# A change to a kernel

A Trainium2 kernel in Tile. Each change is traced through the code before it is run; then its result is given, and at the end why.

## The inputs

From the reference program:

~~~python
D_MODEL = 1024
BATCH = 1
SEQ = 512
DEPTH = 1
CHUNK = 64
D_MLSTM = D_MODEL // 2
D_POOL = D_MODEL - D_MLSTM
N_HEADS = 4
HEAD_DIM = D_MLSTM // N_HEADS
CONV_WIDTH = 4
POOL_WINDOWS = (2, 4, 8, 16)
N_POOL_GROUPS = len(POOL_WINDOWS)
POOL_GROUP_DIM = D_POOL // N_POOL_GROUPS
N_EXPERT_GROUPS = 4
EXPERTS_PER_GROUP = 8
N_EXPERTS = N_EXPERT_GROUPS * EXPERTS_PER_GROUP
TOP_K = 2
D_EXPERT = D_MODEL // 2
MOE_BLOCK = 128
EPS = 1e-6
COL_U = 0
COL_V = COL_U + D_MLSTM
COL_O = COL_V + D_MLSTM
COL_I = COL_O + D_MLSTM
COL_F = COL_I + N_HEADS
COL_P = COL_F + N_HEADS
IN_COLS = COL_P + D_POOL
DEPTH_2 = 2
N_A = DEPTH_2 // 2
N_B = DEPTH_2 - N_A
CHUNK_2 = 128
D_GATE = D_MODEL
N_GROUPS = 8
GROUP_DIM = D_GATE // N_GROUPS
N_HEADS_2 = 8
HEAD_DIM_2 = 64
V_DIM = 2 * HEAD_DIM_2
QK_WIDTH = N_HEADS_2 * 2 * HEAD_DIM_2
V_WIDTH = N_HEADS_2 * V_DIM
Q_BLOCK = 128
D_FF = int(math.ceil(8 * D_MODEL / 3 / 256) * 256)
_drawn_inputs = setup_inputs
def setup_inputs(seed=0):
    out = dict(first_inputs(seed))
    for name, value in second_inputs(seed + 1).items():
        if name != "x":
            out[name + "_2"] = value
    return out
def setup_inputs(seed=0):
    import zlib
    import numpy as np
    out = dict(_drawn_inputs(seed))
    spreads = {}
    factors = {'b_igate': 200.0,
     'b_router_group': 3.08,
     'b_router_expert': 2.745,
     'b_norm_2': 3.422,
     'b_lambda_2': 5.873,
     'b_subln_2': 3.441}
    for name, (base, spread) in spreads.items():
        noise = np.random.default_rng([zlib.crc32(name.encode()), seed]).standard_normal(out[name].shape)
        drawn = base * np.exp(spread * noise) if base else spread * noise
        out[name] = jnp.asarray(drawn.astype(out[name].dtype))
    for name, factor in factors.items():
        out[name] = (out[name] * factor).astype(out[name].dtype)
    return out
~~~

## The kernel

This version passes the check below. Parts that the changes do not touch are left out, as marked.

~~~python
import math
from contextlib import ExitStack
import numpy as np
import concourse.bass as bass
import concourse.bacc as bacc
import concourse.tile as tile
from concourse import mybir
from concourse.bass_utils import run_bass_kernel_spmd
F32 = mybir.dt.float32
F32R = mybir.dt.float32r
I32 = mybir.dt.int32
AF = mybir.ActivationFunctionType
OP = mybir.AluOpType
AX = mybir.AxisListType
S = 512
D = 1024
NT = 4
DT = 8
NH = 4
NE = 32
FF = 2816
EPS = 1e-6
LAM0 = 0.8 - 0.6 * math.exp(-0.3 * 1)
NEG = -1.0e30
BIG = 1 << 20
FSL = (12, 10)
NOVER = 8
def _chunks(w, kts, c0, n=512):
    return np.concatenate([w[k * 128:(k + 1) * 128, c0:c0 + n] for k in kts], axis=1)
def _col(v):
    return np.ascontiguousarray(np.reshape(v, (-1, 128)).T)
COLS = {}
# ... lines 33 to 39 left out
NCOL = _n
SMALL = {}
# ... lines 42 to 45 left out
NSMALL = _n
# ... lines 47 to 74 left out
COFF, CARR = _consts()
def _row_consts():
    pair = np.arange(96, dtype=np.float32)
    thr = 128.0 * (1 + np.arange(96) // 32)
    return np.concatenate([pair, thr, np.arange(1, NOVER + 1)]).astype(np.float32)[None, :]
def layout(a):
    w2, w1 = [], []
    ada = a["ada_w"][0]
    names = []
    def add2(name, arr):
        names.append(("w2", len(w2), name))
        w2.append(arr)
    def add1(name, arr):
        names.append(("w1", len(w1), name))
        w1.append(arr)
# ... lines 90 to 100 left out
    def full(name, w, groups):
        for g in range(groups):
            for h in range(2):
                add2(f"{name}{g}_{h}", _chunks(w, range(4 * h, 4 * h + 4), 512 * g))
# ... lines 105 to 157 left out
class Stream:
    PAIRS = (("w0", "w1"), ("w2", "w3"), ("t0", "t1"), ("t2", "t3"))
    def __init__(self, K, order):
        self.K, self.order = K, order
        self.loaded = self.split = self.next = self.free = 0
        self.raw, self.pair, self.turn, self.rturn = {}, {}, 0, 0
        self.done = set()
        self.ahead, self.npair = 0, 2
        self.stop = self.hold = len(order)
    def fill(self):
        while self.free in self.done:
            self.done.remove(self.free)
            self.free += 1
        while self.loaded < self.stop:
            i = self.loaded
            ap, n, kind, nraw, gain = self.order[i]
            if i >= self.free + nraw:
                break
            self.rturn %= nraw
            t = self.K.sb(f"r{self.rturn}", [128, 2048])
            self.rturn += 1
            self.K.nc.sync.dma_start(t[:, :n], ap)
            self.raw[i] = t
            self.loaded += 1
    def _split(self, i):
        ap, n, kind, _, gain = self.order[i]
        K = self.K
# ... lines 185 to 201 left out
    def get(self):
        i = self.next
        self.next += 1
        self.run(i)
        return self.pair.pop(i)
    def run(self, i=-1):
        while self.split < len(self.order):
            j, kind = self.split, self.order[self.split][2]
            if j > i and (j >= self.loaded or j >= self.hold or len(self.pair) > (self.ahead if kind == "expert" else min(self.ahead, 1)) - (i < 0)):
                break
            self._split(j)
            self.split += 1
            self.fill()
        self.fill()
class Kern:
    def __init__(self, ctx, tc, ap, where):
        self.tc, self.nc, self.ap, self.where = tc, tc.nc, ap, where
        self.pool = ctx.enter_context(tc.tile_pool(name="sb", bufs=1))
        self.pp = ctx.enter_context(tc.tile_pool(name="ps", bufs=1, space=bass.MemoryType.PSUM))
        self.dr = ctx.enter_context(tc.tile_pool(name="dr", bufs=1, space=bass.MemoryType.DRAM))
        ctx.enter_context(tc.manual_schedule())
        self.uid = 0
        self.half = 0
        self.bg, self.ada_w = [], []
        self.sq = {}
    def sb(self, tag, shape, dtype=F32, bufs=1):
        self.uid += 1
        return self.pool.tile(shape, dtype, name=f"{tag}_{self.uid}", tag=tag, bufs=bufs)
    def ps(self, i):
        self.uid += 1
        return self.pp.tile([128, 2, 512], F32, name=f"p{i}_{self.uid}", tag=f"p{i}", bufs=1)
    def bank(self, i):
        self.uid += 1
        return self.pp.tile([128, 512], F32, name=f"q{i}_{self.uid}", tag=f"q{i}", bufs=1)
    def banks4(self, i=None):
        if i is None:
            i = self.half
        self.half = 1 - i
        if i == 0:
            a, b = self.ps(0), self.ps(1)
            return [a[:, 0], a[:, 1], b[:, 0], b[:, 1]]
        a = self.ps(2)
        return [a[:, 0], a[:, 1], self.bank(0), self.bank(1)]
    def mm(self, out, l, r, start, stop):
        self.nc.tensor.matmul(out, lhsT=l, rhs=r, start=start, stop=stop)
    def mm3(self, out, l, r, start, stop):
        (lh, ll), (rh, rl) = l, r
        self.mm(out, lh, rh, start, False)
        self.mm(out, lh, rl, False, False)
        self.mm(out, ll, rh, False, stop)
    def act(self, out, in_, f=AF.Copy, **kw):
        return self.nc.scalar.activation(out, in_, f, **kw)
    def tt(self, out, a, b, op):
        return self.nc.vector.tensor_tensor(out=out, in0=a, in1=b, op=op)
    def ts(self, out, a, s1, s2=None, op0=OP.mult, op1=None):
        if s2 is None:
            return self.nc.vector.tensor_scalar(out, a, s1, None, op0=op0)
        return self.nc.vector.tensor_scalar(out, a, s1, s2, op0=op0, op1=op1)
    def stt(self, out, a, s, b, op0, op1, **kw):
        return self.nc.vector.scalar_tensor_tensor(out, a, s, b, op0=op0, op1=op1, **kw)
    def tpairs(self):
        r = []
        for i in range(4):
            t = self.sb(f"t{i}", [128, 2, 2, S], F32R)
            r += [(t[:, 0, 0], t[:, 0, 1]), (t[:, 1, 0], t[:, 1, 1])]
        return r
    def slot(self, i, shape, dtype=F32):
        return self.sb(f"a{i}", shape, dtype)
    def bc(self, ap, o, n):
        return bass.AP(tensor=ap.tensor, offset=ap.offset + o, ap=[[0, 128], [1, n]])
    def const(self, name):
        o, n = COFF[name]
        return self.cst[:, o:o + n]
    def col(self, name, i=0, n=1):
        o = COLS[name] + i
        return self.cols[:, o:o + n]
    def small_w(self, name, o, n):
        o += SMALL[name]
        return self.small[:, o:o + n]
    def rsqrt(self, s, n, tag):
        y = self.sb(tag + "y", [128, n])
        t = self.sb(tag + "t", [128, n])
        ti = t.bitcast(I32)
        self.nc.vector.tensor_scalar(ti, s.bitcast(I32), 1, None, op0=OP.logical_shift_right)
        self.nc.vector.tensor_scalar(y.bitcast(I32), ti, -1.0, 1597463007.0, op0=OP.mult, op1=OP.add)
        for _ in range(3):
            self.tt(t, y, y, OP.mult)
            self.stt(t, t, -0.5, s, OP.mult, OP.mult)
            self.stt(y, t, 1.5, y, OP.add, OP.mult)
        return y
    def bcast_cols(self, out, cols, n):
        for i in range(n):
            self.nc.tensor.transpose(out[:, i * 128:(i + 1) * 128], cols[:, i:i + 1].to_broadcast([128, 128]),
                                     self.const("ident"))
    def stats_add(self, x, dt, tag="sqacc", scale=1.0):
        if dt == 0:
            self.sq[tag] = self.sb(tag, [128, S])
            self.act(self.sq[tag], x, AF.Square, scale=scale)
        else:
            t = self.sb("sqt", [128, S], bufs=2)
            self.act(t, x, AF.Square, scale=scale)
            self.tt(self.sq[tag], self.sq[tag], t, OP.add)
    def sums(self, out, tag="sqacc"):
        for t in range(NT):
            self.mm(out[:, t:t + 1], self.sq[tag][:, t * 128:(t + 1) * 128], self.const("ones")[:, :1], True, True)
    def rstd(self, bank, tag="sqacc"):
        self.sums(bank, tag)
        ms = self.sb("ms", [128, NT])
        self.ts(ms, bank[:, :NT], 1.0 / D, EPS, OP.mult, OP.add)
        return self.rsqrt(ms, NT, "rs")
    def spread(self, bank, y):
        self.bcast_cols(bank, y, NT)
        r = self.sb("rstdB", [128, S])
        self.act(r, bank)
        return r
    def stats_done(self, bank, rcol=None):
        y = self.rstd(bank)
        if rcol is not None:
            self.nc.vector.tensor_copy(rcol, y)
        return self.spread(bank, y)
    def factor(self, f, at=(10, 22), rcol=None):
        def steps():
            for _ in range(at[0]):
                yield
            y = self.rstd(self.bank(0))
            if rcol is not None:
                self.nc.vector.tensor_copy(rcol, y)
            for _ in range(at[0], at[1]):
                yield
            f["r"] = self.spread(self.bank(0), y)
        self.bg.append(steps())
    def split_scaled(self, hi, lo, x, g):
        self.act(hi, x, AF.Copy, scale=g)
        self.stt(lo, x, g, hi, OP.mult, OP.subtract)
    def split(self, hi, lo, x):
        self.act(hi, x)
        self.tt(lo, x, hi, OP.subtract)
    def step(self):
        for g in list(self.bg):
            try:
                next(g)
            except StopIteration:
                self.bg.remove(g)
    def drain(self):
        while self.bg:
            self.step()
    def group(self, specs, acts, banks, weights_stationary=True, start=True, stop=True):
        for ci, kts in enumerate(specs):
            wh, wl = self.ws.get()
            units = [(i, o) for i in range(len(kts)) for o in range(4)]
            if ci == len(specs) - 1 and stop:
                units = [(i, o) for o in range(4) for i in range(len(kts))]
            for i, o in units:
                kt = kts[i]
                st = start and ci == 0 and i == 0
                sp = stop and ci == len(specs) - 1 and i == len(kts) - 1
                if weights_stationary:
                    c = slice(i * 512 + o * 128, i * 512 + o * 128 + 128)
                    self.mm3(banks[o], (wh[:, c], wl[:, c]), acts[kt], st, sp)
                else:
                    c, r = slice(o * 128, o * 128 + 128), slice(i * 512, i * 512 + 512)
                    self.mm3(banks[o], (acts[kt][0][:, c], acts[kt][1][:, c]), (wh[:, r], wl[:, r]), st, sp)
                self.step()
    def order(self):
        o = []
        def w(name, nraw=4, gain=None):
            k, i = self.where[name]
            o.append((self.ap[k][i], 2048 if k == "w2" else 1024, "split", nraw, gain))
# ... lines 370 to 387 left out
        def full(name, gs, gain=None):
            for g in gs:
                for h in range(2):
                    w(f"{name}{g}_{h}", 2, None if gain is None else (gain, 4 * h))
        def ffn(l):
            f0 = 0
            for s, n in enumerate(FSL):
                for q in range(f0 // 2, (f0 + n) // 2):
                    for h in range(2):
                        w(f"gu{l}_{q}_{h}", 2)
                for g in range(2):
                    for k0 in range(0, n, 4):
                        w(f"dn{l}_{s}_{g}_{k0}", 2)
                f0 += n
# ... lines 402 to 418 left out
        self.xT = self.sb("xT", [128, DT, S])
        for q in range(4):
            nc.sync.dma_start(self.xT[:, 2 * q:2 * q + 2].rearrange("p a t -> p (a t)"), ap["x"][:, q * 1024:(q + 1) * 1024])
        self.ws = Stream(self, self.order())
        self.ada_n = [0, 0]
        self.ada_t = [self.sb(f"r{2 + i}", [128, 2, D]) for i in range(2)]
        self.ada_fill(2)
        self.ws.stop = 1
        self.ws.fill()
        self.ada_fill()
        self.ws.stop = self.ws.hold = self.wide
# ... lines 430 to 440 left out
    def ada_buf(self, k):
        return self.ada_t[k % 4 // 2][:, k % 2]
    def ada_fill(self, most=48):
        done, k = self.ada_n
        while k < min(most, 48, done + 4):
            self.nc.sync.dma_start(self.ada_buf(k), self.ap["w_ada"][k])
            k += 1
        self.ada_n[1] = k
    def load_late(self):
        self.nc.sync.dma_start(self.cst[:, 256:], self.ap["consts"][:, 256:])
        self.nc.sync.dma_start(self.small, self.ap["small"])
    def tmp(self):
        return self.sb("ht", [128, S], bufs=2)
    def mixer(self):
        nc = self.nc
        xT = self.xT
# ... lines 457 to 464 left out
        def scales(j):
            self.modulation(self.mod[:, j:j + 1])
            self.modulation(self.mod[:, 8 + j:9 + j])
            m = self.mod[:, j:j + 9:8]
            self.tt(m, m, self.cols[:, COLS["ada_b"] + j:COLS["ada_b"] + j + 9:8], OP.add)
            self.stt(A1[:, j:j + 1], self.mod[:, j:j + 1], 1.0, self.col("norm1_g", j), OP.add, OP.mult)
# ... lines 471 to 475 left out
        for j in range(DT):
            if j < 2:
                self.tt(xr[j], xT[:, j], rB, OP.mult)
            else:
                nc.gpsimd.tensor_tensor(out=xr[j], in0=xT[:, j], in1=rB, op=OP.mult)
        hl = self.tpairs()
        banks = self.banks4(0) + self.banks4(1)
        def operand(j):
            kw = dict(scale=A1[:, j:j + 1], bias=self.mod[:, 8 + j:9 + j])
            t = self.tmp()
            self.act(hl[j][0], xr[j], AF.Identity, **kw)
            self.act(t, xr[j], AF.Identity, **kw)
            return t
        w = self.ws.get()
        t = operand(0)
        self.tt(hl[0][1], t, hl[0][0], OP.subtract)
        scales(1)
        t = operand(1)
        for j in range(DT):
            wh, wl = w
            if j < 6:
                scales(j + 2)
            if j < 7:
                w = self.ws.get()
                self.tt(hl[j + 1][1], t, hl[j + 1][0], OP.subtract)
            if j < 6:
                t = operand(j + 2)
            if j == 3:
                self.load_late()
            if j == 7:
                self.ws.ahead = 1
                self.ws.run()
            for o in (4, 5, 6, 7, 0, 1, 2, 3):
                c = slice(o * 128, o * 128 + 128) if o < 4 else slice(512, 548) if o == 4 else slice(548 + (o - 5) * 128, 676 + (o - 5) * 128)
                out = banks[o][:36] if o == 4 else banks[o]
                self.mm3(out, (wh[:, c], wl[:, c]), hl[j], j == 0, j == 7)
        gs = self.sb("gs", [36, S])
        self.act(gs, banks[4][:36])
        pr = [self.slot(10 + i, [128, 2, S]) for i in range(2)]
        praw, pw = [pr[0][:, 0], pr[0][:, 1], pr[1][:, 0]], pr[1][:, 1]
        for g in range(3):
            self.act(praw[g], banks[5 + g])
        vtt = [self.slot(4 + i, [128, 2, 2, 257]) for i in range(2)]
        vT = [vtt[t // 2][:, t % 2] for t in range(NT)]
        for t in vtt:
            nc.vector.memset(t[:, :, :, 128:129], 1.0)
        uct = [self.slot(i, [128, 2, S]) for i in range(2)]
        uc = [uct[h // 2][:, h % 2] for h in range(NH)]
        plt = [self.slot(2 + i, [128, 2, S]) for i in range(2)]
        pooled = [plt[g // 2][:, g % 2] for g in range(4)]
        ct = {}
        def tap(o):
            ct[o] = self.tmp()
            self.act(ct[o], banks[o], AF.Identity, scale=self.col("conv_w", 12 + o), bias=self.col("conv_b", o))
        def taps(o):
            t = ct[o]
            for k in (2, 1, 0):
                d = 3 - k
                self.stt(t[:, d:], banks[o][:, :S - d], self.col("conv_w", 4 * k + o), t[:, d:], OP.mult, OP.add)
        def silu(o):
            self.act(uc[o], ct[o], AF.Silu)
        def pool(g, raw):
            P = nc.gpsimd
            src = raw
            for k in range(g + 1):
                dst = pw if (g - k) % 2 == 0 else pooled[g]
                d = 1 << k
                P.tensor_tensor(out=dst[:, d:], in0=src[:, d:], in1=src[:, :S - d], op=OP.add)
                P.tensor_copy(dst[:, :d], src[:, :d])
                src = dst
            ic = COFF["invc"][0] + 16 * g
            out = pooled[g]
            P.tensor_scalar(out[:, 16:], src[:, 16:], 1.0 / (2 << g), None, op0=OP.mult)
            P.tensor_tensor(out=out[:, :16], in0=src[:, :16], in1=self.cst[:, ic:ic + 16], op=OP.mult)
            P.tensor_tensor(out=out, in0=out, in1=raw, op=OP.subtract)
        def side():
            g = self.gate_rows(gs)
            tap(0)
            next(g)
            taps(0)
            tap(1)
            next(g)
            taps(1)
            next(g)
            silu(0)
            silu(1)
            tap(2)
            tap(3)
            for _ in g:
                pass
            for _ in range(17):
                yield
            taps(2)
            taps(3)
            silu(2)
            silu(3)
            for g in range(3):
                pool(g, praw[g])
        self.bg.append(side())
        vb = self.banks4(1)
        self.group(self.HALVES, hl, vb, weights_stationary=False)
        for t in range(NT):
            v = vb[t].rearrange("p (a b e) -> p a b e", a=2, b=2)
            for i in range(2):
                self.act(vT[t][:, :, 129 * i:129 * i + 128], v[:, :, i])
        wh, wl = self.ws.get()
        p3 = self.ps(0)[:, 0]
        for k in range(8):
            c = slice(k * 128, k * 128 + 128)
            self.mm3(p3, (wh[:, c], wl[:, c]), hl[k], k == 0, k == 7)
        self.act(praw[0], p3)
        pool(3, praw[0])
        self.gate_cols()
        qk = []
        for h in range(NH):
            b = self.ps((h + 1) % 2)
            self.mm(b[:, 0], self.small_w("w_q", h * 128, 128), uc[h], True, True)
            self.mm(b[:, 1], self.small_w("w_k", h * 128, 128), uc[h], True, True)
            t = self.slot(6 + h, [128, 2, S])
            self.act(t[:, 0], b[:, 0], AF.Copy, scale=128.0 ** -0.5)
            self.act(t[:, 1], b[:, 1])
            qk.append((t[:, 0], t[:, 1]))
        bp = self.sb("bp", [128, 4])
        self.tt(bp, self.col("b_pool", 0, 4), self.col("pool_scale", 0, 4), OP.mult)
        def pool_out(g):
            b = self.ps(g % 2)[:, 0]
            self.mm(b, self.small_w("w_pool", g * 128, 128), pooled[g], True, True)
            self.act(pooled[g], b, AF.Identity, scale=self.col("pool_scale", g), bias=bp[:, g:g + 1])
        for g in range(3):
            pool_out(g)
        ada = self.ada(16, 48)
        yl = [None] * 8
        so = []
        self.pooled_done = False
        self.bg.append(self.mlstm(qk, vT, uc, so, yl, ada))
        ob = self.banks4(0)
        self.group(self.HALVES, hl, ob)
        sot = self.slot(10, [128, 2, S])
        so += [sot[:, 0], sot[:, 1], self.small_w("w_q", 0, S), self.small_w("w_k", 0, S)]
        for o in range(4):
            self.act(so[o], ob[o], AF.Sigmoid)
        for i in (2, 3):
            t = self.sb(f"t{i}", [128, 2, 2, S], F32R)
            yl[2 * i], yl[2 * i + 1] = (t[:, 0, 0], t[:, 0, 1]), (t[:, 1, 0], t[:, 1, 1])
        pool_out(3)
        for g in range(4):
            self.split(*yl[4 + g], pooled[g])
            self.step()
        self.pooled_done = True
        for g in range(2):
            bk = self.banks4(0)
            self.group(([4, 5, 6, 7],), yl, bk)
            for o in range(4):
                d = 4 * g + o
                self.stt(xT[:, d], bk[o], self.mod[:, 16 + d:17 + d], xT[:, d], OP.mult, OP.add)
        self.drain()
        self.G2 = self.sb("G2", [128, 8])
        self.stt(self.G2, self.mod[:, 24:32], 1.0, self.col("norm2_g", 0, 8), OP.add, OP.mult)
        self.h2t = [self.slot(i, [128, 2, S]) for i in range(4)]
        h2 = [self.h2t[dt // 2][:, dt % 2] for dt in range(DT)]
        def logits(dt):
            self.mm(self.lT[:36], self.small_w("w_r", dt * 36, 36), h2[dt], dt == 0, dt == 7)
        def shift():
            while self.ada_n[0] < 40:
                next(ada)
                yield
            self.lT = self.ps(0)[:, 0]
            sb = self.ps(1)
            for dt in range(DT):
                self.mm(sb[:, 0, :36], self.mod[:, 32 + dt:33 + dt].to_broadcast([128, 128]), self.small_w("w_r", dt * 36, 36), dt == 0, dt == 7)
            self.tt(self.rbias, self.rbias, sb[:, 0, :36], OP.add)
            yield
            shb = self.ps(1)
            for dt in range(DT):
                nc.tensor.transpose(shb[:, dt // 4, (dt % 4) * 128:(dt % 4) * 128 + 128], self.mod[:, 32 + dt:33 + dt].to_broadcast([128, 128]),
                                    self.const("ident"))
            self.shift = self.slot(8, [128, D])
            self.act(self.shift, shb.rearrange("p a b -> p (a b)"))
            yield
            for dt in range(4):
                logits(dt)
                yield
        for g in range(2):
            bk = self.banks4(g)
            if g == 1:
                self.bg.append(shift())
            self.group(([0, 1, 2, 3],), yl, bk)
            self.drain()
            for o in range(4):
                d = 4 * g + o
                self.stt(xT[:, d], bk[o], self.mod[:, 16 + d:17 + d], xT[:, d], OP.mult, OP.add)
                self.act(h2[d], xT[:, d], AF.Copy, scale=self.G2[:, d:d + 1])
                self.stats_add(xT[:, d], d)
                if g == 1:
                    logits(d)
        self.ada_gf = ada
        self.ws.ahead, self.ws.npair = 3, 4
    def modulation(self, out):
        t = self.ada_buf(self.ada_n[0])
        self.stt(t, t, 1.0, self.crow, OP.mult, OP.mult, accum_out=out)
        self.ada_n[0] += 1
        self.ada_fill()
    def ada(self, c0, c1):
        for c in range(c0, c1):
            self.modulation(self.mod[:, c:c + 1])
            if c % 8 == 7:
                m = self.mod[:, c - 7:c + 1]
                self.tt(m, m, self.col("ada_b", c - 7, 8), OP.add)
            yield
    def gate_rows(self, gs):
        nc = self.nc
        t = self.sb("E", [4, 2, S], bufs=2)
        fg, a = t[:, 0], t[:, 1]
        b, c = self.sb("W", [4, S], bufs=2), self.sb("W", [4, S], bufs=2)
        ig = gs[0:4]
        self.ts(ig, ig, self.gb[:, 0:1], None, OP.add)
        self.act(a, gs[32:36])
        self.ts(fg, a, self.gb[:, 1:2], None, OP.add)
        self.act(a, fg, AF.Abs)
        self.act(a, a, AF.Exp, scale=-1.0)
        yield
        self.ts(b, a, 1.0, None, OP.add)
        self.act(c, b, AF.Ln)
        yield
        self.stt(a, b, -1.0, a, OP.add, OP.subtract)
        self.act(b, c, AF.Exp, scale=-1.0)
        yield
        self.tt(a, a, b, OP.mult)
# ... lines 704 to 712 left out
        self.tt(fg, b, a, OP.subtract)
        self.td = self.sb("totd", [4, NH, NT])
        self.tt(self.td, self.const("ident")[:4, :4].unsqueeze(2).to_broadcast([4, NH, NT]),
                b[:, 127::128].unsqueeze(1).to_broadcast([4, NH, NT]), OP.mult)
    def gate_cols(self):
        nc = self.nc
        tr = self.bank(1)
        for t in range(NT):
            s = slice(t * 128, t * 128 + 128)
            nc.tensor.transpose(tr[:, 4 * t:4 * t + 4], self.gi[:, s], self.const("ident")[:4, :4])
            nc.tensor.transpose(tr[:, 16 + 4 * t:20 + 4 * t], self.gm[:, s], self.const("ident")[:4, :4])
        self.mm(tr[:, 32:48], self.const("ones")[:4, :], self.td.rearrange("p h c -> p (h c)"), True, True)
        g = self.sb("gcols", [128, 48])
        self.act(g, tr[:, :48])
        self.colx = self.sb("colx", [128, NT, NT, NH])
        tot = g[:, 32:48].rearrange("p (h c) -> p c h", h=NH)
        for j in range(NT):
            nc.vector.tensor_copy(self.colx[:, j, j], g[:, 4 * j:4 * j + 4])
            for c in range(j + 1, NT):
                self.tt(self.colx[:, j, c], self.colx[:, j, c - 1], tot[:, c - 1], OP.add)
        self.em = self.sb("em", [128, 16])
        self.act(self.em, g[:, 16:32], AF.Exp, scale=-1.0)
    def mlstm(self, qk, vT, uc, so, yl, ada):
        nc = self.nc
        num = [None] * NH
        Pa, Pb = self.slot(11, [128, 2, S]), self.sb("gs", [128, 256])
        P = [Pa[:, 0], Pa[:, 1, :384], Pb, Pa[:, 1, 384:]]
        sq = self.sb("msq", [128, NH, NT])
        dn = self.sb("mdn", [128, NH, NT])
        scl = self.sb("mscl", [128, NH, NT])
        def scores(h, j, bm):
            n = S - 128 * j
            sp = self.bank((j + 1) % 2)
            self.mm(sp[:, :n], qk[h][1][:, j * 128:(j + 1) * 128], qk[h][0][:, j * 128:], True, True)
            W = self.sb("W", [128, S], bufs=2)
            self.stt(W[:, :128], bm[:, j * 128:(j + 1) * 128], self.colx[:, j, j, h:h + 1], self.const("mneg"), OP.add, OP.add)
            self.act(W[:, :128], W[:, :128], AF.Exp)
            for c in range(j + 1, NT):
                self.act(W[:, (c - j) * 128:(c - j + 1) * 128], bm[:, c * 128:(c + 1) * 128], AF.Exp,
                         bias=self.colx[:, j, c, h:h + 1])
            self.tt(P[j], sp[:, :n], W[:, :n], OP.mult)
        def values(h, t, pv):
            a, i = h // 2, h % 2
            for j in range(t + 1):
                self.mm(pv[:, t // 2, (t % 2) * 256:(t % 2) * 256 + 129], P[j][:, (t - j) * 128:(t - j + 1) * 128],
                        vT[j][:, a, 128 * i:128 * i + 129], j == 0, j == t)
        def moments(h, pv):
            i = h % 2
            v = pv.rearrange("p a (b e) -> p a b e", b=2)
            num[h] = self.slot(6 + h, [128, NT, 128])
            self.act(num[h].rearrange("p (a b) e -> p a b e", a=2), v[:, :, :, i:i + 128])
            nc.vector.tensor_copy(dn[:, h].rearrange("p (a b) -> p a b", a=2), v[:, :, :, 128 * (1 - i)])
            for t in range(NT):
                junk = self.sb("sqt", [128, S], bufs=2)
                self.act(junk[:, :128], num[h][:, t], AF.Square, accum_out=sq[:, h, t:t + 1])
        def scales(h0):
            s = slice(h0, h0 + 2)
            f = lambda x: x[:, s].rearrange("p h t -> p (h t)")
            r, t = self.sb("mr", [128, 2, NT]), self.sb("mt", [128, 2, NT])
            self.stt(r, dn[:, s], -1.0, dn[:, s], OP.mult, OP.max)
            self.tt(r, r, self.em.rearrange("p (t h) -> p h t", h=NH)[:, s], OP.max)
            nc.vector.reciprocal(r, r)
            self.stt(t, sq[:, s], 1.0 / 128, r, OP.mult, OP.mult)
            self.tt(t, t, r, OP.mult)
            self.ts(t, t, EPS, None, OP.add)
            y = self.rsqrt(t.rearrange("p h t -> p (h t)"), 8, "mrs")
            self.tt(scl[:, s], y.rearrange("p (h t) -> p h t", h=2), r, OP.mult)
        def output(h):
            if h == 0:
                for i in range(2):
                    t = self.sb(f"t{i}", [128, 2, 2, S], F32R)
                    yl[2 * i], yl[2 * i + 1] = (t[:, 0, 0], t[:, 0, 1]), (t[:, 1, 0], t[:, 1, 1])
            for t in range(NT):
                self.act(num[h][:, t], num[h][:, t], AF.Copy, scale=scl[:, h, t:t + 1])
            b = self.bank(h % 2)
            for t in range(NT):
                nc.tensor.transpose(b[:, t * 128:(t + 1) * 128], num[h][:, t], self.const("ident"))
            t1 = self.tmp()
            nc.gpsimd.tensor_scalar(uc[h], uc[h], self.col("mlstm_skip", h), None, op0=OP.mult)
            self.stt(t1, b, self.col("mlstm_norm_g", h), uc[h], OP.mult, OP.add)
            self.tt(t1, t1, so[h], OP.mult)
            self.split(*yl[h], t1)
        for h in range(NH):
            bm0 = self.bank(0)
            self.mm(bm0, self.const("ident")[:4, h:h + 1].to_broadcast([4, 128]), self.bm, True, True)
            bm = self.sb("sqt", [128, S], bufs=2)
            self.act(bm, bm0)
            yield
            for j in range(NT):
                scores(h, j, bm)
                yield
            if h == 2:
                scales(0)
            next(ada)
            yield
            next(ada)
            yield
            pv = self.ps(2)
            for t in range(NT):
                values(h, t, pv)
                if t > 0:
                    next(ada)
                    yield
            moments(h, pv)
            yield
        scales(2)
        yield
        for h in range(NH):
            while not self.pooled_done:
                yield
            output(h)
            next(ada)
            yield
    def route(self):
        nc = self.nc
        h2 = [self.h2t[dt // 2][:, dt % 2] for dt in range(DT)]
        rs = self.rstd(self.bank(0))
        lT = self.sb("gs", [36, S])
        self.act(lT, self.lT[:36])
        lb = self.bank(1)
        for t in range(NT):
            nc.tensor.transpose(lb[:, t * 36:t * 36 + 36], lT[:, t * 128:(t + 1) * 128], self.const("ident")[:36, :36])
        self.h2d = self.dr.tile([S, D], F32, name="h2d")
        for t in range(NT):
            bk = self.ps((1, 2, 0)[t % 3])
            for dt in range(DT):
                nc.tensor.transpose(bk[:, dt // 4, (dt % 4) * 128:(dt % 4) * 128 + 128], h2[dt][:, t * 128:(t + 1) * 128],
                                    self.const("ident"))
            ht = self.slot(4 + t, [128, D])
            self.act(ht, bk.rearrange("p a b -> p (a b)"), AF.Copy, scale=rs[:, t:t + 1])
            nc.gpsimd.tensor_tensor(out=ht, in0=ht, in1=self.shift, op=OP.add)
            nc.sync.dma_start(self.h2d[t * 128:(t + 1) * 128], ht)
        self.xg = [self.slot(i, [128, D]) for i in range(3)]
        for x in self.xg:
            nc.gpsimd.memset(x, 0.0)
        L = self.sb("L", [128, NT, 36])
        self.tt(L, lb[:, :144].rearrange("p (t e) -> p t e", t=NT), rs.unsqueeze(2).to_broadcast([128, NT, 36]), OP.mult)
        self.tt(L, L, self.rbias.unsqueeze(1).to_broadcast([128, NT, 36]), OP.add)
        def first_max(v, n, w, tag):
            m = self.sb(tag + "m", [128, NT])
            nc.vector.tensor_reduce(m, v, AX.X, OP.max)
            oh = self.sb(tag + "o", [128, NT, n])
            self.tt(oh, v, m.unsqueeze(2).to_broadcast([128, NT, n]), OP.is_equal)
            self.tt(oh, oh, w.unsqueeze(1).to_broadcast([128, NT, n]), OP.mult)
            f = self.sb(tag + "f", [128, NT])
            nc.vector.tensor_reduce(f, oh, AX.X, OP.max)
            self.tt(oh, oh, f.unsqueeze(2).to_broadcast([128, NT, n]), OP.is_equal)
            return oh, m
# ... lines 861 to 869 left out
        A = self.slot(10, [128, 3, NT, 4, 8])
# ... lines 871 to 874 left out
        rk = self.bank(0)
        self.mm(rk[:, :128], self.const("lower"), Af[:, 2].rearrange("p t e -> p (t e)"), True, False)
        for u in range(3):
            self.mm(rk[:, u * 32 + 32:128], self.const("ones"), Af[:, 2, u].unsqueeze(1).to_broadcast([128, 3 - u, 32]), False, u == 2)
        pay = self.slot(11, [128, 2, NT, 32])
        po = COFF["pay"][0]
# ... lines 881 to 887 left out
        def table(blk):
            rb = rank
            if blk > 0:
                rb = self.sb("rankb", [128, 2, NT])
                self.ts(rb, rank, -128.0 * blk, None, OP.add)
            oh = self.slot(9, [128, 8, 128])
            self.tt(oh, self.const("slots").unsqueeze(1).to_broadcast([128, 8, 128]),
                    rb.rearrange("p k t -> p (k t)").unsqueeze(2).to_broadcast([128, 8, 128]), OP.is_equal)
            for i in range(8):
                self.mm(tab[:, blk * 32:blk * 32 + 32], oh[:, i], pay[:, i // NT, i % NT], i == 0, i == 7)
        def indices(w0, w1):
            n = w1 - w0
            T, z = self.sb(f"T{w0}", [128, n]), self.sb(f"Tz{w0}", [128, n])
            self.ts(z, tab[:, w0:w1], 0.0, float(BIG), OP.is_equal, OP.mult)
            self.stt(T, tab[:, w0:w1], -1.0, z, OP.add, OP.add)
            gidx, sidx = self.sb(f"gidx{w0}", [128, n], I32), self.sb(f"sidx{w0}", [128, n], I32)
            self.ts(z, T, 512.0, -512.0, OP.is_ge, OP.mult)
            self.tt(gidx, T, z, OP.add)
            nc.vector.tensor_copy(sidx, T)
            return gidx, sidx
        table(0)
        self.gidx, self.sidx = indices(0, 32)
        def later():
# ... lines 911 to 926 left out
            for t in range(NT):
                self.mm(tab[:, 128:160], self.const("ones"), Af[:, 2, t], t == 0, t == NT - 1)
            cnt = self.sb("cnt", [1, 32])
            self.act(cnt, tab[0:1, 128:160])
# ... lines 931 to 945 left out
            nc.vector.tensor_reduce(pr, lst, AX.X, OP.add)
            self.ts(ex, pr, 32.0, -32.0, OP.is_ge, OP.mult)
            self.tt(ex, ex, pr, OP.add)
            w = self.sb("exw", [1, NOVER])
            self.ts(w, pr, 64.0, -32.0, OP.is_ge, OP.mult)
            self.tt(ex, ex, w, OP.add)
            self.over = self.sb("overi", [1, 1 + 2 * NOVER], I32)
            nc.vector.tensor_copy(self.over, novf)
        self.route_later = later
    def gather(self, e):
        self.nc.gpsimd.indirect_dma_start(out=self.xg[e % 3], out_offset=None, in_=self.h2d[:, :],
                                          in_offset=bass.IndirectOffsetOnAxis(ap=self.gidx[:, e:e + 1], axis=0),
                                          bounds_check=S - 1, oob_is_err=False)
    def scatter(self, y, idx):
        self.nc.gpsimd.indirect_dma_start(out=self.y2[:, :], out_offset=bass.IndirectOffsetOnAxis(ap=idx, axis=0),
                                          in_=y, in_offset=None, bounds_check=2 * S - 1, oob_is_err=False)
    def experts(self):
        nc = self.nc
        self.y2 = self.dr.tile([2 * S, D], F32, name="y2")
        for e in range(2):
            self.gather(e)
        for _ in self.ada_gf:
            pass
        self.ws.stop = self.ws.hold = len(self.ws.order)
        self.ws.run()
        XT, ACT = {}, {}
        def x_t(e):
            b = self.ps(1)
            x = self.xg[e % 3]
            for k in range(8):
                nc.tensor.transpose(b[:, k // 4, (k % 4) * 128:(k % 4) * 128 + 128], x[:, k * 128:(k + 1) * 128], self.const("ident"))
            th = self.slot(3 + 2 * (e % 2), [128, D], F32R)
            tl = self.slot(4 + 2 * (e % 2), [128, D], F32R)
            f = b.rearrange("p a b -> p (a b)")
            self.act(th, f)
            self.tt(tl, f, th, OP.subtract)
            XT[e] = (th, tl)
        def gu(e, h, banks):
            th, tl = XT[e]
            for g in range(2):
                wh, wl = self.ws.get()
                for i in range(4):
                    k = 4 * h + i
                    c, r = slice(k * 128, k * 128 + 128), slice(i * 512, i * 512 + 512)
                    self.mm3(banks[:, g], (th[:, c], tl[:, c]), (wh[:, r], wl[:, r]), k == 0, k == 7)
        def act_t(e):
            b = self.bank(0)
            a = ACT[e]
            for k in range(4):
                nc.tensor.transpose(b[:, k * 128:k * 128 + 128], a[:, k * 128:(k + 1) * 128], self.const("ident"))
            t = self.slot(7 + e % 2, [128, 2, 512], F32R)
            self.act(t[:, 0], b)
            self.tt(t[:, 1], b, t[:, 0], OP.subtract)
            ACT[e] = t
        def down(e):
            t = ACT.pop(e)
            b = self.ps(2)
            for g in range(2):
                wh, wl = self.ws.get()
                for k in range(4):
                    c, r = slice(k * 128, k * 128 + 128), slice(k * 512, k * 512 + 512)
                    self.mm3(b[:, g], (t[:, 0, c], t[:, 1, c]), (wh[:, r], wl[:, r]), k == 0, k == 3)
            yo = self.slot(9 + e % 2, [128, D])
            self.act(yo, b.rearrange("p a b -> p (a b)"))
            self.scatter(yo, self.sidx[:, e:e + 1])
        x_t(0)
        self.route_later()
        for e in range(NE + 1):
            if e < NE:
                banks = self.ps(0)
                gu(e, 0, banks)
            if e > 0:
# ... lines 1018 to 1030 left out
    def overflow(self):
        nc, tc = self.nc, self.tc
        _, (n,) = nc.values_load_multi_w_load_instructions(self.over[0:1, 0:1], min_val=0, max_val=NOVER)
        with tc.For_i(0, n, 1) as i:
# ... lines 1035 to 1045 left out
            nc.gpsimd.indirect_dma_start(out=x, out_offset=None, in_=self.h2d[:, :],
                                         in_offset=bass.IndirectOffsetOnAxis(ap=gi[:, 0:1], axis=0),
                                         bounds_check=S - 1, oob_is_err=False)
            b = self.ps(1)
            for k in range(8):
                nc.tensor.transpose(b[:, k // 4, (k % 4) * 128:(k % 4) * 128 + 128], x[:, k * 128:(k + 1) * 128], self.const("ident"))
            xt = self.slot(1, [128, D])
            self.act(xt, b.rearrange("p a b -> p (a b)"))
            def weights(c):
                w = self.sb(f"t{c % 2}", [128, 2048])
                nc.sync.dma_start(w, self.ap["we"][bass.ds(e * 6 + c, 1)].rearrange("o p c -> (o p) c"))
                return w
            gub = self.ps(0)
            for c in range(4):
                w = weights(c)
                for k in range(4):
                    kk = 4 * (c // 2) + k
                    self.mm(gub[:, c % 2], xt[:, kk * 128:kk * 128 + 128], w[:, k * 512:(k + 1) * 512], kk == 0, kk == 7)
            sg = self.slot(11, [128, 2, 512])
            self.act(sg[:, 0], gub[:, 0], AF.Silu)
# ... lines 1066 to 1070 left out
            self.act(at, b)
            yb = self.ps(2)
            for g in range(2):
                w = weights(4 + g)
                for k in range(4):
                    self.mm(yb[:, g], at[:, k * 128:k * 128 + 128], w[:, k * 512:(k + 1) * 512], k == 0, k == 3)
            yo = self.slot(9, [128, D])
            self.act(yo, yb.rearrange("p a b -> p (a b)"))
# ... lines 1079 to 1081 left out
        xT = self.xT
# ... lines 1083 to 1091 left out
        hl = self.tpairs()
# ... lines 1093 to 1100 left out
    HALVES = ([0, 1, 2, 3], [4, 5, 6, 7])
    def gmlp(self, hl):
        nc = self.nc
        xT = self.xT
# ... lines 1105 to 1128 left out
        def residual():
            r = self.spread(self.ps(2)[:, 0], f["r1"])
            for dt in range(DT):
                self.stt(xT[:, dt], xT[:, dt], self.col("final_g", dt), r, OP.mult, OP.mult)
# ... lines 1133 to 1174 left out
        return self.residual_stage(self.HALVES, zl, lambda d: self.col("ffn_norm_2", d))
    def residual_stage(self, specs, acts, gain=None, last=True, plain=False):
        hl = self.tpairs() if gain is not None or plain else None
        for g in range(2):
# ... lines 1179 to 1192 left out
        return hl
    def ffn(self, l, hl, gain=None, plain=False):
        f = {}
        self.factor(f)
# ... lines 1197 to 1215 left out
        return nxt
    def attention(self, hl):
        nc = self.nc
        lam = self.sb("gs", [1, 384])
# ... lines 1220 to 1277 left out
    def heads(self, qT, kT, v, nlam, sg, ol):
# ... lines 1279 to 1282 left out
        def scores(h, t, Lh):
# ... lines 1284 to 1288 left out
            E = self.sb("E", [128, 2, S], bufs=2)
# ... lines 1290 to 1301 left out
        def turn(h, t, E):
            n = (t + 1) * 128
            tp = self.bank(0)
            for j in range(t + 1):
                nc.tensor.transpose(tp[:, j * 128:(j + 1) * 128], E[:, 0, j * 128:(j + 1) * 128], self.const("ident"))
            self.act(aTb[h % 2][:, 0:t + 1, t * 128:(t + 1) * 128], tp[:, :n].rearrange("p (j t) -> p j t", t=128))
        def values(h):
            av = self.bank(1)
            for j in range(NT):
                self.mm(av[:, j * 128:], v[j][:, h * 128:(h + 1) * 128], aTb[h % 2][:, j, j * 128:], j == 0, j == NT - 1)
            t = self.sb("sqt", [128, S], bufs=2)
            self.act(t, av, AF.Square)
            self.act(oT[:, h % 3], av)
            return t
        def squares(h, t):
            b = self.bank(1)
            for j in range(NT):
                self.mm(b[:, j:j + 1], t[:, j * 128:(j + 1) * 128], self.const("ones")[:, :1], True, True)
            self.ts(ssq[:, h % 2], b[:, :NT], 1.0 / 128, EPS, OP.mult, OP.add)
        def norm(h, y):
            b = self.bank(1)
            self.bcast_cols(b, y[:, (h % 2) * 4:(h % 2) * 4 + 4], NT)
            t = self.tmp()
            self.stt(t, oT[:, h % 3], sg, b, OP.mult, OP.mult)
            a = self.slot(h // 2 + 4 * (h % 2), [128, 2, S], F32R)
            ol[h] = (a[:, 0], a[:, 1])
            self.split(*ol[h], t)
# ... lines 1329 to 1343 left out
        late, before = None, None
        for h in range(8):
# ... lines 1346 to 1349 left out
            for t in range(NT):
                E = scores(h, t, Lh)
# ... lines 1352 to 1363 left out
    def finish(self):
        rB = self.stats_done(self.bank(0))
        for dt in range(DT):
            if dt % 2 == 0:
                t = self.sb("E", [128, 2, S], bufs=2)
            self.stt(t[:, dt % 2], self.xT[:, dt], self.col("final_norm_2", dt), rB, OP.mult, OP.mult)
            (self.nc.sync if dt % 2 else self.nc.scalar).dma_start(self.ap["out"][dt], t[:, dt % 2])
NRAW, AHEAD = 4, (1, 3)
def build(nc, ap, where, dbg=None):
    with tile.TileContext(nc) as tc, ExitStack() as ctx:
        K = Kern(ctx, tc, ap, where)
# ... lines 1375 to 1380 left out
        hl = K.combine()
        hl = K.gmlp(hl)
        hl = K.ffn(0, hl, plain=True)
        hl = K.attention(hl)
        K.ffn(1, hl)
        K.finish()
def program(arrs, where, dbg=()):
    nc = bacc.Bacc("TRN2", target_bir_lowering=False, num_devices=1)
    ap = {}
    for n, v in arrs.items():
        ap[n] = nc.dram_tensor(f"in_{n}", v.shape, mybir.dt.from_np(v.dtype), kind="ExternalInput").ap()
    ap["out"] = nc.dram_tensor("out_0_dram", (DT, 128, S), F32, kind="ExternalOutput").ap()
    build(nc, ap, where, {n: nc.dram_tensor("dbg_" + n, s, F32, kind="ExternalOutput").ap() for n, s in dbg})
    return nc
def kernel(**inputs):
    arrs, where = layout({k: np.asarray(v) for k, v in inputs.items()})
    nc = program(arrs, where)
    r = run_bass_kernel_spmd(nc, [{f"in_{n}": v for n, v in arrs.items()}], core_ids=[0])
    out = r.results[0]["out_0_dram"]
    return np.ascontiguousarray(out.reshape(D, S).T).reshape(1, S, D)
~~~

## The check

Each version is built for the chip and then run in the instruction-level simulator with its race detector on. The run must end, and the outputs must be finite and agree with the reference within bounds. A version can fail by a data race, a semaphore race, a deadlock, NaN or inf, wrong values, a read of memory that it has not written, or a refusal by the build. The simulator fills memory that was never written with NaN and refuses most reads of bytes that still belong to an earlier tile. Tile gives a tile its slot at its first write; tiles of one tag take their slots in the order in which the code first writes them, while other ready work may be reordered; a deadlock over slots is found when the kernel is built.

## Change 1, to the kernel above

~~~diff
--- before.py
+++ after.py
@@ -579,30 +579,33 @@
             for i in range(2):
                 self.act(vT[t][:, :, 129 * i:129 * i + 128], v[:, :, i])
         wh, wl = self.ws.get()
-        p3 = self.ps(0)[:, 0]
+        b = self.ps(0)
         for k in range(8):
             c = slice(k * 128, k * 128 + 128)
-            self.mm3(p3, (wh[:, c], wl[:, c]), hl[k], k == 0, k == 7)
-        self.act(praw[0], p3)
+            self.mm3(b[:, 0], (wh[:, c], wl[:, c]), hl[k], k == 0, k == 7)
+        self.act(praw[0], b[:, 0])
         pool(3, praw[0])
-        self.gate_cols()
+        bp = self.sb("bp", [128, 4])
+        self.tt(bp, self.col("b_pool", 0, 4), self.col("pool_scale", 0, 4), OP.mult)
+        def pool_out(g, b):
+            self.mm(b, self.small_w("w_pool", g * 128, 128), pooled[g], True, True)
+            self.act(pooled[g], b, AF.Identity, scale=self.col("pool_scale", g), bias=bp[:, g:g + 1])
         qk = []
-        for h in range(NH):
-            b = self.ps((h + 1) % 2)
+        def query_key(h, b):
             self.mm(b[:, 0], self.small_w("w_q", h * 128, 128), uc[h], True, True)
             self.mm(b[:, 1], self.small_w("w_k", h * 128, 128), uc[h], True, True)
             t = self.slot(6 + h, [128, 2, S])
             self.act(t[:, 0], b[:, 0], AF.Copy, scale=128.0 ** -0.5)
             self.act(t[:, 1], b[:, 1])
             qk.append((t[:, 0], t[:, 1]))
-        bp = self.sb("bp", [128, 4])
-        self.tt(bp, self.col("b_pool", 0, 4), self.col("pool_scale", 0, 4), OP.mult)
-        def pool_out(g):
-            b = self.ps(g % 2)[:, 0]
-            self.mm(b, self.small_w("w_pool", g * 128, 128), pooled[g], True, True)
-            self.act(pooled[g], b, AF.Identity, scale=self.col("pool_scale", g), bias=bp[:, g:g + 1])
-        for g in range(3):
-            pool_out(g)
+        pool_out(0, b[:, 1])
+        query_key(0, self.ps(2))
+        pool_out(1, self.bank(0))
+        self.gate_cols()
+        query_key(1, self.ps(1))
+        pool_out(2, self.bank(0))
+        query_key(2, self.ps(2))
+        query_key(3, self.ps(0))
         ada = self.ada(16, 48)
         yl = [None] * 8
         so = []
@@ -617,7 +620,7 @@
         for i in (2, 3):
             t = self.sb(f"t{i}", [128, 2, 2, S], F32R)
             yl[2 * i], yl[2 * i + 1] = (t[:, 0, 0], t[:, 0, 1]), (t[:, 1, 0], t[:, 1, 1])
-        pool_out(3)
+        pool_out(3, self.ps(0)[:, 0])
         for g in range(4):
             self.split(*yl[4 + g], pooled[g])
             self.step()
@@ -636,9 +639,6 @@
         def logits(dt):
             self.mm(self.lT[:36], self.small_w("w_r", dt * 36, 36), h2[dt], dt == 0, dt == 7)
         def shift():
-            while self.ada_n[0] < 40:
-                next(ada)
-                yield
             self.lT = self.ps(0)[:, 0]
             sb = self.ps(1)
             for dt in range(DT):
@@ -655,21 +655,36 @@
             for dt in range(4):
                 logits(dt)
                 yield
+        def rest():
+            for _ in ada:
+                yield
+                yield
+        def late_shift():
+            for _ in range(7):
+                yield
+            yield from shift()
+        while self.ada_n[0] < 32:
+            next(ada)
+        self.bg.append(rest())
         for g in range(2):
             bk = self.banks4(g)
             if g == 1:
-                self.bg.append(shift())
+                while self.ada_n[0] < 40:
+                    next(ada)
+                self.bg.append(late_shift())
             self.group(([0, 1, 2, 3],), yl, bk)
-            self.drain()
+            if g == 1:
+                self.drain()
             for o in range(4):
                 d = 4 * g + o
                 self.stt(xT[:, d], bk[o], self.mod[:, 16 + d:17 + d], xT[:, d], OP.mult, OP.add)
+                self.stats_add(xT[:, d], d)
                 self.act(h2[d], xT[:, d], AF.Copy, scale=self.G2[:, d:d + 1])
-                self.stats_add(xT[:, d], d)
                 if g == 1:
                     logits(d)
-        self.ada_gf = ada
         self.ws.ahead, self.ws.npair = 3, 4
+        self.ws.stop = len(self.ws.order)
+        self.ws.fill()
     def modulation(self, out):
         t = self.ada_buf(self.ada_n[0])
         self.stt(t, t, 1.0, self.crow, OP.mult, OP.mult, accum_out=out)
@@ -792,6 +807,7 @@
             self.stt(t1, b, self.col("mlstm_norm_g", h), uc[h], OP.mult, OP.add)
             self.tt(t1, t1, so[h], OP.mult)
             self.split(*yl[h], t1)
+        left = [0, 1]
         for h in range(NH):
             bm0 = self.bank(0)
             self.mm(bm0, self.const("ident")[:4, h:h + 1].to_broadcast([4, 128]), self.bm, True, True)
@@ -803,7 +819,10 @@
                 yield
             if h == 2:
                 scales(0)
-            next(ada)
+            if h == 3 and self.pooled_done:
+                output(left.pop(0))
+            else:
+                next(ada)
             yield
             next(ada)
             yield
@@ -811,17 +830,18 @@
             for t in range(NT):
                 values(h, t, pv)
                 if t > 0:
-                    next(ada)
+                    if h == 3 and self.pooled_done and t == 2:
+                        output(left.pop(0))
+                    elif t < 3:
+                        next(ada)
                     yield
             moments(h, pv)
             yield
         scales(2)
-        yield
-        for h in range(NH):
-            while not self.pooled_done:
-                yield
+        while not self.pooled_done:
+            yield
+        for h in left + [2, 3]:
             output(h)
-            next(ada)
             yield
     def route(self):
         nc = self.nc
@@ -964,9 +984,7 @@
         self.y2 = self.dr.tile([2 * S, D], F32, name="y2")
         for e in range(2):
             self.gather(e)
-        for _ in self.ada_gf:
-            pass
-        self.ws.stop = self.ws.hold = len(self.ws.order)
+        self.ws.hold = len(self.ws.order)
         self.ws.run()
         XT, ACT = {}, {}
         def x_t(e):
~~~

### Trace

1. The diff, hunk by hunk.
 - Mixer, after `vb`: `p3` becomes `b[:, 0]` of `ps(0)`. `pool_out` takes a bank, and `query_key` is a function. The order becomes pool_out(0) on `b[:, 1]`, heads 0 to 3 on `ps(2)`, `ps(1)`, `ps(2)`, `ps(0)`, pool_out(1) and (2) on `bank(0)`, with `gate_cols` in the middle.
 - `pool_out(3, self.ps(0)[:, 0])`.
 - `shift()` loses its `while self.ada_n[0] < 40` loop.
 - `rest()`, `late_shift()`, a `while self.ada_n[0] < 32` loop and a `< 40` loop are added. Drain runs only at g == 1, `stats_add` moves ahead of the `h2` write, and `ws.stop` and `fill()` come at mixer's end.
 - `mlstm`: `left = [0, 1]`; some `next(ada)` calls are replaced by `output(...)` or dropped.
 - `experts`: the `ada_gf` loop and the stop assignment are gone; `hold` stays.

2. PSUM in the first hunk. `vb = self.banks4(1)` is `ps(2)`, `bank(0)`, `bank(1)`, read by the `vT` activations before any reuse. `b = self.ps(0)` is two banks: the projection accumulates in bank 0 and pool_out(0) is one start/stop matmul in bank 1, so neither start flag clears the other's bits (the Trainium skill's PSUM page: the clear covers one 2 KiB bank). The queries use fresh tiles of their tags, each copied out at once. The output shape of `bank(0)` is [128, 512], as pool_out needs. This closes.

3. Who writes `pooled[0..2]` and `uc`? `side()` yields 17 times, so its 18th step does `taps(2)` through `pool(2, ...)`. The `vb` group has 2 specs x 16 units = 32 steps, so side is finished before `pool_out(0, ...)` and before `uc[3]` is read. `bp` is written before pool_out. `gate_cols` uses `gi`, `gm` and `td`, all from `gate_rows`, and precedes mlstm, the reader of `colx`. Nothing is missing here.

4. Steps of `mlstm`. It is appended just before the `ob` group: 32 steps there, then four `self.step()` calls after the splits, 36 in all, then `self.pooled_done = True`. Yields per head: 1 after `bm`, 4 after scores, 2 around the ada calls, 3 in the t loop (t = 1, 2, 3), 1 after moments: 11. Heads 0 to 2 end at step 33. Step 34 is `bm` of head 3, steps 35 to 38 are its scores, step 39 reaches `if h == 3 and self.pooled_done`. Steps 37 onward run with the flag set, so the branch calls `output(0)`.

5. Is `output(0)` legal that early? It takes tags `t0` and `t1` for `yl[0..3]`; `hl` last feeds the `ob` group, finished at step 32. `scl` for heads 0 and 1 comes from `scales(0)` at h == 2. `so` is filled before the flag. Its bank tile has tag q0, while `pv` sits in `ps(2)` and the residual group in `ps(0)`, `ps(1)`. At t == 2 `output(1)` uses q1, also free. The remaining list `left + [2, 3]` becomes [2, 3], after `scales(2)`. Closed.

6. How many modulations are done now? `scales(j)` for eight j makes 16. In mlstm, heads 0 to 2 each make one call after scores, one after the next yield, then one at t = 1 and one at t = 2; `elif t < 3` skips t = 3. That is 4 each, 12. Head 3: output replaces the first, the second is made, t = 1 is made, t = 2 is output, t = 3 nothing: 2. Total 14, covering c = 16 to 29, so `ada_n[0]` is 30. Before the change the count was 4 x 5 + 4 = 24, reaching 40.

7. First readers of `mod`. `self.mod[:, 16 + d:17 + d]` in the residual loop is read after step 52. Eight calls are complete by head 1's t = 2, and c = 23 adds the bias for columns 16 to 23. Those columns are good.

8. Next reader: after the loop stands `self.drain()`, then the unchanged
 `self.stt(self.G2, self.mod[:, 24:32], 1.0, self.col("norm2_g", 0, 8), OP.add, OP.mult)`.
 The drain runs mlstm only; `rest()` is not appended yet. Does anything bring `ada_n` to 32 before it? The new `while self.ada_n[0] < 32: next(ada)` stands after `def late_shift`, later in program order than the G2 line; the G2 lines lie between two hunks and did not move. So at G2 columns 24 to 29 hold dot products without `ada_b` (the add runs at c = 31), and columns 30 and 31 have no earlier write in the printed code. The later writes of 30 and 31 are ordered after this read as write-after-read, so Tile keeps the stale read.

9. What do columns 30 and 31 hold? The tile's allocation lines are left out; the only printed writers of `mod` are accumulator outputs, per column, and the bias adds. Without an unseen memset, these bytes hold the simulator's NaN fill. G2[:, 6:8] = (NaN + 1) * g is NaN, then `self.act(h2[d], xT[:, d], AF.Copy, scale=self.G2[:, d:d + 1])` makes h2[6] and h2[7] NaN, and the logits with them. Had they been cleared, the missing dot products and bias would give wrong values instead.

10. Remaining places. In g == 0, 16 steps of `rest()` make 8 calls, 32 to 40; the `< 40` loop has at most little left. `next(ada)` from outside is allowed while `rest` is suspended. `late_shift` runs with `banks4(1)` = `ps(2)`, `q0`, `q1` held, and takes `ps(0)` and `ps(1)`, whose g == 0 contents are read by then. Drain at g == 1 exhausts ada to 48, so the `r2` and `r3` buffers are finished before `self.ws.fill()` takes those tags. `stats_add` before the h2 write only reads `xT`. No deadlock appears in the printed lines.

11. Weighing. The slots, banks and stream changes close. The G2 read comes before the modulations it needs, on every schedule, as the counts are fixed when the code is traced. Unwritten columns show as NaN on the way, ahead of any comparison of values. The forecast is NaN, with an outright unwritten-read report or wrong values as less likely readings of the same fault.

Verdict before the run: it produces NaN or inf (chance of passing: 3 in 100).

### Result

The version read memory that it had not written, or went out of bounds.

~~~text
RuntimeError: Attempt to read data for sbuf tensor mod_13_93 (id: 18) accessed memory that's partially uninitialized
~~~

## Trying a fix

Step 8 found it: the `G2` line reads `mod` columns 24 to 31 at `ada_n[0]` 30, and the message's `mod_13_93` is partially uninitialized, as columns 30 and 31 would leave it. The `< 32` loop must precede that read. The `< 40` loop already precedes `shift()`.

~~~diff
--- before.py
+++ after.py
@@ -633,4 +633,6 @@
                 self.stt(xT[:, d], bk[o], self.mod[:, 16 + d:17 + d], xT[:, d], OP.mult, OP.add)
         self.drain()
+        while self.ada_n[0] < 32:
+            next(ada)
         self.G2 = self.sb("G2", [128, 8])
         self.stt(self.G2, self.mod[:, 24:32], 1.0, self.col("norm2_g", 0, 8), OP.add, OP.mult)
@@ -664,6 +666,4 @@
                 yield
             yield from shift()
-        while self.ada_n[0] < 32:
-            next(ada)
         self.bg.append(rest())
         for g in range(2):
~~~

Two calls of `next(ada)` now follow the drain of `mlstm`. The second writes column 31 and adds `ada_b` to columns 24 to 31 before it yields, so `G2` reads finished values. The totals of 32, 40 and 48 stay as they were, and no tile is added. The remaining risk is a fault hidden behind this one, in the early outputs, the late shift or the earlier weight loads, which rest partly on left-out lines. Chance of passing: 88 in 100.

The patched version passed the check.

The patched version passed, though it was not run on a chip. The pass confirms that G2 needed the two missing calls first. The patch cures the fault and gives up nothing of the change: the same calls run, moved ahead of one read. "Must precede" is strong, since restoring two dropped calls in `mlstm` would also reach 32. "The drain of `mlstm`" is loose: `mlstm` has already ended at step 47, so that `self.drain()` finds nothing of it to run.

## Why change 1 failed

By the message, this read was refused because the bytes that it accesses are not all written, so here every call that writes a column has to stand before that column's reader in program order. Before the change, the 24 calls inside `mlstm` supplied this by the time of `self.drain()`. A chip would be harmed (not run): by the code's order, G2 columns 6 and 7 would come from leftover bytes and the other six would miss their bias.

The trace in hindsight. The trace had the cause right, but not the kind of failure: NaN was expected, and the read itself was refused. Step 6 and the program order in step 8 decided it. False steps: 8, "The drain runs mlstm only", where `mlstm` ended at step 47, inside the first residual group, which leaves the count of 30 as it is; 9, "G2[:, 6:8] = (NaN + 1) * g is NaN", where the run stopped at the read of `mod`; 11, "Unwritten columns show as NaN on the way" and "outright unwritten-read report or wrong values as less likely readings", where that report is what came. Step 9 leaned on the left-out allocation of `mod`; the message settles that nothing cleared it fully. The patched version showed no second fault.

To carry over. When calls of a shared generator are dropped or swapped for other work, recount how many have run by each fixed reader of its columns, and check that any catch-up loop stands before that reader in program order. In this check the unwritten columns were reported at the read, before a NaN could travel.
